# A change to a kernel

A Trainium2 kernel in raw Bass. Each change is traced through the code before it is run; then its result is given, and at the end why.

## The inputs

From the reference program:

~~~python
D_MODEL = 1024
BATCH = 1
SEQ = 1024
DEPTH = 1
N_MIXERS = 2
N_META = 16
CHUNK = 64
FRONT_PAD = CHUNK - N_META
MLSTM_HEADS = 4
MLSTM_DQK = 128
MLSTM_DV = 256
GLA_HEADS = 4
GLA_DK = 128
GLA_DV = 256
GLA_GATE_RANK = 16
GLA_TAU = 16.0
N_GROUPS = 4
EXPERTS_PER_GROUP = 8
N_EXPERTS = N_GROUPS * EXPERTS_PER_GROUP
TOP_K = 2
D_EXPERT = 512
MOE_BLOCK = 128
DEEPNORM_ALPHA = (2.0 * DEPTH) ** 0.25
DEEPNORM_BETA = (8.0 * DEPTH) ** -0.25
LN_EPS = 1e-5
NEG = -1e30
kernel_name = "hybrid_mlstm_gla_hier_moe_deepnorm"
~~~

The reference program's inputs, by name, type and shape:

~~~text
x: float32 [1, 1024, 1024]
meta_tokens: float32 [16, 1024]
l0_w_in: float32 [1024, 3080]
l0_b_gates: float32 [8]
l0_head_norm_w: float32 [1024]
l0_w_out: float32 [1024, 1024]
l0_ln1_g: float32 [1024]
l0_ln1_b: float32 [1024]
l0_w_group: float32 [1024, 4]
l0_b_group: float32 [4]
l0_w_router: float32 [1024, 32]
l0_b_router: float32 [32]
l0_w_gate: float32 [32, 1024, 512]
l0_w_up: float32 [32, 1024, 512]
l0_w_down: float32 [32, 512, 1024]
l0_ln2_g: float32 [1024]
l0_ln2_b: float32 [1024]
l1_w_in: float32 [1024, 3088]
l1_w_gate_up: float32 [16, 512]
l1_b_gate: float32 [512]
l1_head_norm_w: float32 [1024]
l1_w_out: float32 [1024, 1024]
l1_ln1_g: float32 [1024]
l1_ln1_b: float32 [1024]
l1_w_group: float32 [1024, 4]
l1_b_group: float32 [4]
l1_w_router: float32 [1024, 32]
l1_b_router: float32 [32]
l1_w_gate: float32 [32, 1024, 512]
l1_w_up: float32 [32, 1024, 512]
l1_w_down: float32 [32, 512, 1024]
l1_ln2_g: float32 [1024]
l1_ln2_b: float32 [1024]
~~~

## The kernel

This version passes the check below. Parts that the changes do not touch are left out, as marked.

~~~python
import concourse.bass as bass
from concourse import mybir
F32 = mybir.dt.float32
F32R = mybir.dt.float32r
BF16 = mybir.dt.bfloat16
I32 = mybir.dt.int32
U32 = mybir.dt.uint32
ALU = mybir.AluOpType
ACT = mybir.ActivationFunctionType
AX = mybir.AxisListType.X
P = 128
D = 1024
KC = D // P
NMETA = 16
T = 1024
NT = T // P
# ... lines 17 to 20 left out
DV = 256
QSCALE = DQ ** -0.5
ALPHA = 2.0 ** 0.25
EPS = 1e-5
NEG = -1e30
GROUPS = 4
PER_GROUP = 8
NE = 32
# ... lines 29 to 33 left out
ITEMS = NE + EXTRA
# ... lines 35 to 37 left out
K_TILES = ((0, 3), (3, 6), (6, 8))
# ... lines 39 to 53 left out
def build(nc, hcat, w_in, b_gates, head_norm_w, w_out, ln1_g, ln1_b, w_group, b_group, w_router,
# ... lines 55 to 60 left out
    ys = nc.dram_tensor("expert_rows", (2 * T, D), F32).ap()
# ... lines 62 to 64 left out
    offsets = {}
    def at(name, shape, dt=F32):
        n = 1
        for s in shape[1:]:
            n *= s
        t = nc.alloc_sbuf_tensor_at(name, list(shape), dt, offset=cursor[0])
        offsets[name] = cursor[0]
        cursor[0] += (n * (2 if dt == BF16 else 4) + 31) // 32 * 32
        assert cursor[0] <= nc.sbuf_usable_end, (name, cursor[0])
        return t
    ident = at("ident", [P, P])
    identb = at("identb", [P, P], BF16)
    maskb = at("maskb", [P, P], BF16)
# ... lines 78 to 84 stand in the diff
    hnw = at("hnw", [P, KC])
    wg_raw = at("wg_raw", [P, KC, 2 * H])
# ... lines 87 to 106 left out
    lst = at("lst", [P, 2, 6])
# ... lines 108 to 111 left out
    r_iota = at("r_iota", [P, P])
# ... lines 113 to 119 left out
    wts = at("wts", [P, NT, 2])
    fsum = at("fsum", [P, NT, 2])
    fneg = at("fneg", [P, NT])
    fsq = at("fsq", [P, NT])
    fvar = at("fvar", [P, NT])
    frs = at("frs", [P, NT])
    ftmp = at("ftmp", [P, NT])
# ... lines 127 to 157 left out
    vext = [at(f"vext{i}", [P, H, DV + 1]) for i in range(2)]
# ... lines 159 to 171 left out
    r_kn = at("r_kn", [P, 4, NT, 2])
    r_eq = at("r_eq", [P, NT, 2, EXTRA], BF16)
    def over(t, name, shape, dt=F32):
        return nc.alloc_sbuf_tensor_at(name, list(shape), dt, offset=offsets[t])
# ... lines 176 to 188 left out
    xg = [at(f"xg{i}", [P, D]) for i in range(2)]
# ... lines 190 to 195 left out
    yt = [at(f"yt{i}", [P, D]) for i in range(2)]
    tix = [at(f"tix{i}", [P, 1], I32) for i in range(2)]
    dix = [at(f"dix{i}", [P, 1], I32) for i in range(2)]
# ... lines 199 to 218 left out
    r_g4 = at("r_g4", [P, NT, GROUPS])
    r_s = at("r_s", [P, 4, NT])
    cursor[0] = offsets["qsT"]
# ... lines 222 to 225 left out
    assert cursor[0] <= offsets["r_kn"]
    cursor[0] = offsets["qsT"]
    r_ohrx = at("r_ohrx", [P, NT, 2, P], BF16)
    cursor[0] = offsets["qsT"]
    r_pr = at("r_pr", [P, NT, 2, NE], BF16)
    r_c8 = at("r_c8", [P, NT, 2, 8])
    assert cursor[0] <= offsets["r_kn"]
    hh = [over(("raw1", "whi0")[n // 4], f"hh{n}", [P, 4, D])[:, n % 4, :] for n in range(NT)]
# ... lines 234 to 242 stand in the diff
    N_BANK = (4, 5)
    U_BANK = (6, 7)
    Z_BANK = (0, 1, 4, 5)
    LIST_COLS = slice(0, NE)
    RANK_COLS = slice(64, 64 + NE)
    COUNT_COLS = slice(128, 128 + NE)
    CC_COLS = slice(384, 384 + NL)
# ... lines 250 to 259 left out
    e_lo = [sem(f"e_lo{k}") for k in range(3)]
# ... lines 261 to 267 left out
    tix_ready = [sem(f"tix_ready{s}") for s in range(2)]
    dix_ready = [sem(f"dix_ready{s}") for s in range(2)]
    scattered = [sem(f"scattered{s}") for s in range(2)]
    rows_landed = [sem(f"rows_landed{n}") for n in range(NT)]
    names = """wg_in small_in xm_landed ln1_in consts xT_mm x_hi x_lo wg_hi wg_lo wo_hi wo_lo grow_mm grow_cp
        gtok_mm g_cols g_logs b_mm aT_mm m_rows mb_mm g_arg gate_exp
        wi_arg wi_exp cm_split wi_split cm_in wi_in hi_done lo_done unit_mm unit_cp
        v_mm v_cp ones_ready kx_mm ks_done ksm_done e_mm ew_done s_mm sw_done b_row_mm qs_done n_mm num_done
        u_mm c_done rs_done nn_done gated_done ot_mm o_hi o_lo y_mm z_done h1_done h1_scale h1_mm ht_mm ht_cp lg_mm lg_done
# ... lines 277 to 283 stand in the diff
    down_w = w_down.rearrange("e (p k) n -> e p (k n)", k=FC)
# ... lines 285 to 300 left out
    def _(sp):
# ... lines 302 to 348 left out
        def load_expert(j, e, k, parts=range(2)):
            src = (gate_w, up_w, down_w)[k]
            for p in parts:
                wait(sp, e_lo[k], j * 2 + (p - 1))
                half = src[e, :, halves(p)] if isinstance(e, int) else src[bass.ds(e, 1), :, halves(p)].rearrange("e p n -> p (e n)")
# ... lines 354 to 362 left out
        sp.dma_start(wgr[:, :, 0:GROUPS], w_group.rearrange("(p k) n -> p k n", k=KC)).then_inc(N["ln1_in"], 16)
# ... lines 364 to 369 stand in the diff
            sp.wait_ge(stored[s], units_stored(s, UNITS - 1))
# ... lines 371 to 374 left out
        for c in range(2, NT):
            load_qk(c)
            load_o(c)
            if c == 5:
                sp.wait_ge(N["cc_out"], 16)
                sp.dma_start(cgb[:].rearrange("p a n -> p (a n)"), cc_dram.rearrange("(o a) n -> o (a n)", o=1).to_broadcast([P, 2 * NL])).then_inc(N["cc_in"], 16)
# ... lines 381 to 401 left out
        pairs_m1 = sp.value_load(npm1[0:1, 0:1], min_val=NE // 2 - 1, max_val=ITEMS // 2 - 1)
        def expert_of(j):
            return sp.value_load(eidx[0:1, bass.ds(j, 1)], min_val=0, max_val=NE - 1)
        with sp.Fori(3, pairs_m1) as i:
# ... lines 406 to 411 left out
        j = pairs_m1 * 2 + 1
# ... lines 413 to 415 left out
        sp.wait_ge(N["g_mm"], pairs_m1 * 4 + 4)
# ... lines 417 to 440 stand in the diff
        g = nc.gpsimd
        g.memset(ident[:], 0.0)
# ... lines 443 to 450 left out
        g.affine_select(out=ident[:], in_=ident[:], compare_op=ALU.not_equal, fill=1.0, base=0, pattern=[[-1, P]], channel_multiplier=1).then_inc(N["consts"], 1)
# ... lines 452 to 455 left out
        g.affine_select(out=selpos[:], in_=selpos[:], compare_op=ALU.not_equal, fill=1.0, base=0, pattern=[[-1, H], [0, P]], channel_multiplier=1)
# ... lines 457 to 463 stand in the diff
        g.iota(r_thr[:].bitcast(I32), [[P, 8]], base=P, channel_multiplier=0)
        pool.drain()
        g.tensor_copy(r_iota[:], r_iota[:].bitcast(I32))
        g.tensor_copy(r_val0[:], r_val0[:].bitcast(I32))
        g.tensor_copy(r_val1[:], r_val1[:].bitcast(I32))
        g.tensor_copy(r_thr[:], r_thr[:].bitcast(I32)).then_inc(N["consts"], 1)
        def store(u):
# ... lines 471 to 475 left out
            else:
                t0, t1 = ((0, 4), (4, 8))[a] if kind == "q" else K_TILES[a]
                dst = qk_rows[t0:t1, 0 if kind == "q" else 1, :, b, :].rearrange("n d t -> d n t")
                pool.dma_start(dst, stage[s][:, 0:(t1 - t0) * P].rearrange("d (n t) -> d n t", t=P)).then_inc(stored[s], 16)
# ... lines 480 to 483 left out
        pool.wait_ge(N["lo_done"], lo_count(4))
# ... lines 485 to 497 stand in the diff
                g.tensor_copy(rows, tokrow[:, bass.ds(j, 1)]).then_inc(tix_ready[b], 2)
                pool.wait_ge(N["xgT_mm"], (j - 1) * 2)
                pool.wait_ge(tix_ready[b], j - b + 2)
# ... lines 501 to 523 stand in the diff
        pool.wait_ge(N["routed_n"], 1)
        pool.wait_ge(N["routed_x"], 1)
        pairs_m2 = pool.value_load(npm1[0:1, 2:3], min_val=NE // 2 - 2, max_val=ITEMS // 2 - 2)
        with pool.Fori(STATIC // 2, pairs_m2) as i:
# ... lines 528 to 535 stand in the diff
        def hi_count_part(g, part):
            act.wait_ge(raw_landed[g % 2], 16 * (g // 2 + g % 2))
            c = halves(part)
            a.activation(whi[g % 2][:, c], raw[g % 2][:, c], ACT.Copy).then_inc(N["hi_done"], 1)
# ... lines 540 to 542 left out
        def hi_first(part):
            act.wait_ge(first_landed[part], 16)
            c = slice(part * 1024, (part + 1) * 1024)
            a.activation(whi[0][:, c], raw[0][:, c], ACT.Copy).then_inc(N["hi_done"], 1)
        def wo_hi(q, ks_):
            act.wait_ge(out_landed[q], 16)
            act.wait_ge(N["v_mm"], len(VU) - 1 + q)
            for k in ks_:
                c = slice(k * 512, (k + 1) * 512)
                a.activation(whi[q][:, c], raw_out[q][:, c], ACT.Copy, scale=hnw[:, k:k + 1]).then_inc(N["wo_hi"], 1)
        def x_hi(n):
            for q in (2 * n, 2 * n + 1):
                half = q % 2
                act.wait_ge(N["xT_mm"], q + 1)
                a.activation(xhi[:, 4 * half:4 * half + 4, tile_cols(n)], ps[4 + q % 4][:].rearrange("p (k t) -> p k t", k=4), ACT.Copy).then_inc(N["x_hi"], 1)
        def x_hi_meta():
            act.wait_ge(N["xT_mm"], 2 * NT + 1)
            a.activation(xhl[:, :, 0:NMETA], ps[4][:, 0:KC * NMETA].rearrange("p (k t) -> p k t", k=KC), ACT.Copy)
            a.activation(xhi[:, :, 0:NMETA], ps[4][:, 0:KC * NMETA].rearrange("p (k t) -> p k t", k=KC), ACT.Copy).then_inc(N["x_hi"], 1)
        def evac(u):
# ... lines 563 to 568 left out
            elif kind == "q":
                a.activation(stage[s][:], ps[s][:], ACT.Copy, scale=QSCALE).then_inc(N["unit_cp"], 1)
            else:
# ... lines 572 to 575 left out
                a.activation(stage[s][:, 0:w - m0], ps[s][:, m0:w], ACT.Copy).then_inc(N["unit_cp"], 1)
# ... lines 577 to 581 left out
        a.activation(wg16[:, :, 0:2 * H], wg_raw[:], ACT.Copy).then_inc(N["wg_hi"], 1)
# ... lines 583 to 590 left out
        for u in range(NT, UNITS):
# ... lines 592 to 594 left out
            if u == Q0 - 1:
                act.wait_ge(N["g_cols"], 1)
                a.activation(gtmp[:], glf[:], ACT.Exp, scale=-1.0).then_inc(N["g_logs"], 1)
# ... lines 598 to 603 left out
            if u == K0 + 2:
                act.wait_ge(N["wi_arg"], 1)
                a.activation(wi[:], wi[:], ACT.Exp).then_inc(N["wi_exp"], 1)
            if u == K0 + 4:
                act.wait_ge(N["g_arg"], 1)
                a.activation(gexp[:], garg[:], ACT.Exp)
                a.activation(wprev[:], warg[:], ACT.Exp).then_inc(N["gate_exp"], 1)
        hi(5)
        def v_evac(i):
            m, q = VU[i]
            act.wait_ge(N["v_mm"], i + 1)
            if m == NT:
                act.wait_ge(N["cm_in"], 48)
                act.wait_ge(N["wi_in"], 48)
                a.activation(vext[1][0:2 * NMETA, 2 * q:2 * q + 2, 0:DV], ps[V_BANK[q]][0:2 * NMETA, :].rearrange("p (h d) -> p h d", h=2), ACT.Copy).then_inc(N["v_cp"], 1)
            else:
                wait(act, N["u_mm"], 4 * m if m else 0)
                a.activation(vext[m % 2][:, 2 * q:2 * q + 2, 0:DV], ps[V_BANK[q]][:].rearrange("p (h d) -> p h d", h=2), ACT.Copy).then_inc(N["v_cp"], 1)
# ... lines 622 to 632 left out
        def gated_hi(c):
            for q in range(2):
                act.wait_ge(N["ot_mm"], 2 * c + q + 1)
                a.activation(xhi[:, 4 * q:4 * q + 4, tile_cols(c)], ps[U_BANK[q]][:].rearrange("p (k t) -> p k t", k=4), ACT.Copy).then_inc(N["o_hi"], 1)
        def copies(c):
            wait(act, N["gated_done"], c)
            for h in range(H):
                act.wait_ge(N["n_mm"], 4 * c + h + 1)
                a.activation(num[:, h, :], ps[N_BANK[h % 2]][:, 0:DV + 1], ACT.Copy).then_inc(N["num_done"], 1)
        def logit_constants():
            act.wait_ge(N["cc_mm"], 1)
            a.activation(ccs[:], ps[N_BANK[0]][0:2, CC_COLS], ACT.Copy).then_inc(N["cc_cp"], 1)
# ... lines 645 to 677 left out
        def z_T(i):
            for q in range(2):
# ... lines 680 to 683 left out
                a.activation(h1T[:, 4 * q:4 * q + 4, :], ps[U_BANK[q]][:].rearrange("p (k t) -> p k t", k=4), ACT.Copy).then_inc(N["ht_cp"], 1)
        def hi_expert(j, k, p):
            wait(act, ex_landed[k][p], j * 16 + 16)
            if k == 0:
                wait(act, N["g_mm"], j * 2 + (p - 1))
# ... lines 689 to 692 left out
            a.activation(whi[k][:, halves(p)], raw_e[k][:, halves(p)], ACT.Copy).then_inc(e_hi[k], 1)
        def xg_hi(j, b):
            for q in range(2):
                wait(act, N["xgT_mm"], j * 2 + (q + 1))
                if q == 0:
                    wait(act, N["u2_mm"], j * 2 - 2)
                a.activation(xghi[b][:, 4 * q:4 * q + 4, :].rearrange("p k t -> p (k t)"), ps[q][:], ACT.Copy).then_inc(N["xg_hi"], 1)
        def silu(j):
            wait(act, N["g_mm"], j * 2 + 2)
            wait(act, N["gu_done"], j)
            a.activation(sg[:], ps[2][:], ACT.Silu).then_inc(N["silu_done"], 1)
        def hidden_hi(j):
            wait(act, N["guT_mm"], j + 1)
            wait(act, N["y2_mm"], j * 3)
            a.activation(ghi[:].rearrange("p k t -> p (k t)"), ps[4][:], ACT.Copy).then_inc(N["g_hi"], 1)
        def y_out(j, b, q):
            if q == 0:
                wait(act, scattered[b], (j - b) * 8)
            wait(act, N["y2_mm"], j * 3 + (1 + 2 * q))
            a.activation(yt[b][:, q * 512:(q + 1) * 512], ps[5 + q][:], ACT.Copy).then_inc(N["y_cp"], 1)
# ... lines 713 to 719 left out
        for q in range(2):
            act.wait_ge(N["h1_mm"], q + 1)
            a.activation(z1[1][:, q * 512:(q + 1) * 512], ps[Z_BANK[2 + q]][:], ACT.Copy).then_inc(N["h1_done"], 1)
        act.wait_ge(N["h1_done"], NT + 1)
        act.dma_start(h1_dram[T - P:T, :], z1[1][:]).then_inc(h1_stored[1], 16)
# ... lines 725 to 730 stand in the diff
        hi_expert(1, 0, 0)
        xg_hi(1, 1)
        hi_expert(1, 0, 1)
# ... lines 734 to 752 stand in the diff
                silu(j + 1)
            if ahead == 2:
                hi_expert(j + 2, 0, 1)
# ... lines 756 to 762 stand in the diff
            if ahead:
# ... lines 764 to 767 left out
        pairs_m1 = act.value_load(npm1[0:1, 0:1], min_val=NE // 2 - 1, max_val=ITEMS // 2 - 1)
        with act.Fori(3, pairs_m1) as i:
            item(i * 2, 0)
# ... lines 771 to 796 stand in the diff
        tt, ts, stt = v.tensor_tensor, v.tensor_scalar, v.scalar_tensor_tensor
        def rsqrt(y, x, tmp):
            ts(x, x, EPS, None, ALU.add)
            dve.drain()
            newton_rsqrt(y, x, tmp)
        def newton_rsqrt(y, x, tmp):
            ts(y.bitcast(I32), x.bitcast(I32), -0.5, float(0x5F3759DF), ALU.mult, ALU.add)
            dve.drain()
            for _ in range(3):
                tt(tmp, y, y, ALU.mult)
                dve.drain()
                stt(tmp, tmp, -0.5, x, ALU.mult, ALU.mult)
                dve.drain()
                stt(y, tmp, 1.5, y, ALU.add, ALU.mult)
                dve.drain()
# ... lines 812 to 831 left out
        def wo_lo(q, ks_):
            for k in ks_:
                dve.wait_ge(N["wo_hi"], KC * q + k + 1)
                c = slice(k * 512, (k + 1) * 512)
                stt(wlo[q][:, c], raw_out[q][:, c], hnw[:, k:k + 1], whi[q][:, c].bitcast(F32), ALU.mult, ALU.subtract).then_inc(N["wo_lo"], 1)
        def x_lo(n):
            for q in (2 * n, 2 * n + 1):
                half = q % 2
                dve.wait_ge(N["x_hi"], q + 1)
                cols = (slice(None), slice(4 * half, 4 * half + 4), tile_cols(n))
                tt(xlo[cols], ps[4 + q % 4][:].rearrange("p (k t) -> p k t", k=4), xhi[cols].bitcast(F32), ALU.subtract).then_inc(N["x_lo"], 1)
# ... lines 843 to 870 left out
        stt(glf[:], gts[:, :, H:2 * H], -1.0, gts[:, :, H:2 * H], ALU.mult, ALU.max).then_inc(N["g_cols"], 1)
        lo(2)
        dve.wait_ge(N["g_logs"], 1)
        ts(gtmp[:], gtmp[:], 1.0, None, ALU.add).then_inc(N["g_cols"], 1)
        dve.wait_ge(N["g_logs"], 2)
        stt(glf[:], gts[:, :, H:2 * H], 0.0, gtmp[:], ALU.min, ALU.subtract).then_inc(N["g_cols"], 1)
# ... lines 877 to 898 left out
        tt(wi[:].rearrange("p (n t) -> p n t", t=P), mcar[:, 1:NG].unsqueeze(2).to_broadcast([H, NT, P]), cm[:, 1:, :], ALU.subtract).then_inc(N["wi_arg"], 1)
# ... lines 900 to 930 left out
        tt(ks[0:2 * NMETA], ps[F_BANK[0]][0:2 * NMETA, :].rearrange("p (h d) -> p h d", h=H), gtmp[0:2 * NMETA, 0, :].unsqueeze(2).to_broadcast([2 * NMETA, H, DQ]), ALU.mult).then_inc(N["ksm_done"], 1)
        dve.wait_ge(N["cm_in"], 48)
        for h in range(H):
            dve.wait_ge(N["u_mm"], h + 1)
            v.tensor_copy(cst[:, h, 0:DV], ps[U_BANK[h % 2]][:, 0:DV])
            ts(cst[:, h, DV:DV + 1], ps[U_BANK[h % 2]][:, DV:DV + 1], 0.5, None, ALU.mult).then_inc(N["c_done"], 1)
# ... lines 937 to 940 left out
        def scale_k(c):
            dve.wait_ge(N["kx_mm"], c + 2)
            dve.wait_ge(N["u_mm"], 4 * c + 4)
            tt(ks[:], ps[F_BANK[0]][:].rearrange("p (h d) -> p h d", h=H), gexp[:, 1, 1 + c, :].unsqueeze(2).to_broadcast([P, H, DQ]), ALU.mult).then_inc(N["ks_done"], 1)
# ... lines 945 to 948 left out
        def head_norm(c):
# ... lines 950 to 963 left out
            mean = bmv[:, :, 0:1].rearrange("p h o -> p (h o)")
# ... lines 965 to 975 left out
        def gated_lo(c):
            for q in range(2):
                dve.wait_ge(N["o_hi"], 2 * c + q + 1)
                cols = (slice(None), slice(4 * q, 4 * q + 4), tile_cols(c))
# ... lines 980 to 986 left out
        def residual(i, q):
# ... lines 988 to 993 left out
            stt(z1[i % 2][:, s], hres[i % 2][:, s], ALPHA, ps[Z_BANK[(2 * i + q) % 4]][:], ALU.mult, ALU.add).then_inc(N["z_done"], 1)
# ... lines 995 to 1016 left out
        def shift(i):
            b = i % 2
            stt(h1t[b][:], h1t[b][:], lmv[:, b, 2:3], b1[:], ALU.mult, ALU.add).then_inc(N["h1_done"], 1)
# ... lines 1020 to 1025 left out
        def logit_terms():
            dve.wait_ge(N["cc_in"], 16)
            dve.wait_ge(N["ln1_in"], 16 * 8)
            dve.wait_ge(N["ones_ready"], 1)
            dve.wait_ge(N["n_mm"], 4 * NT)
            dve.wait_ge(N["consts"], 3)
# ... lines 1032 to 1036 left out
        def choice(i):
            b, row = i % 2, lg[:, i, :]
            dve.wait_ge(N["lg_mm"], i + 1)
            stt(row, cgb[:, 0, :], lmv[:, b, 0:1], ps[F_BANK[0]][:, 0:NL], ALU.mult, ALU.add).then_inc(N["lg_done"], 1)
# ... lines 1041 to 1058 left out
            tt(r_a[:, i, :], r_oh[:, i, 0, :], r_oh[:, i, 1, :], ALU.add).then_inc(N["r_hot"], 1)
# ... lines 1060 to 1071 left out
        def slots(i):
# ... lines 1073 to 1077 left out
            tt(r_ohr[i % 2][:], iota_s, r_rank[:, i, :].unsqueeze(2).to_broadcast([P, 2, P]), ALU.is_equal).then_inc(N["r_slot"], 1)
# ... lines 1079 to 1103 left out
        def item_list():
# ... lines 1105 to 1112 left out
            ts(npm1[:, 2:3], npm1[:, 0:1], -1.0, None, ALU.add).then_inc(N["routed_n"], 1)
# ... lines 1114 to 1123 left out
        def past_128_items():
# ... lines 1125 to 1127 left out
            tt(base, base, over_c, ALU.add)
            dve.drain()
            stt(item_x, over_c, 1.0, base, ALU.min, ALU.mult)
            dve.drain()
            tt(r_eq[:].rearrange("p n k j -> p (n k) j"), r_iota[:, 1:EXTRA + 1].unsqueeze(1).to_broadcast([P, 2 * NT, EXTRA]),
               item_x.unsqueeze(2).to_broadcast([P, 2 * NT, EXTRA]), ALU.is_equal)
        def past_128_values():
            dve.drain()
            tt(r_rhsx[0], r_eq[:], r_val0[:].unsqueeze(1).unsqueeze(3).to_broadcast([P, NT, 2, EXTRA]), ALU.mult)
            tt(r_rhsx[1], r_eq[:], r_val1[:].unsqueeze(2).unsqueeze(3).to_broadcast([P, NT, 2, EXTRA]), ALU.mult)
        def past_128_slots(half):
            slot = pairs(r_kn[:, 2])
            m = slice(half * NT, half * NT + NT)
            tt(r_ohrx[:].rearrange("p n k s -> p (n k) s")[:, m, :], r_iota[:].unsqueeze(1).to_broadcast([P, NT, P]), slot[:, m].unsqueeze(2).to_broadcast([P, NT, P]), ALU.is_equal).then_inc(N["rx_done"], 1)
        def rows_past_128():
            dve.wait_ge(N["rx_mm"], 1)
# ... lines 1144 to 1152 stand in the diff
            dve.drain()
            tt(r_s[:, 2, :], r_s[:, 2, :], r_s[:, 3, :], ALU.mult)
            dve.drain()
# ... lines 1156 to 1169 stand in the diff
            weigh(c)
            if c < NT - 1:
# ... lines 1172 to 1228 left out
        ts(inverse_diag[:], ident[:], lmv[:, 1, 2:3], None, ALU.mult).then_inc(N["h1_scale"], 1)
        choice(NT - 1)
        marks(NT - 1)
        def lo_expert(j, k, p):
            wait(dve, e_hi[k], j * 2 + (p + 1))
            tt(wlo[k][:, halves(p)], raw_e[k][:, halves(p)], whi[k][:, halves(p)].bitcast(F32), ALU.subtract).then_inc(e_lo[k], 1)
        slots(NT - 1)
        so_far(NT - 1)
        dve.drain()
# ... lines 1238 to 1243 stand in the diff
                s = slice(4 * q, 4 * q + 4)
                tt(xglo[b][:, s, :].rearrange("p k t -> p (k t)"), ps[q][:], xghi[b][:, s, :].rearrange("p k t -> p (k t)").bitcast(F32), ALU.subtract).then_inc(N["xg_lo"], 1)
# ... lines 1246 to 1250 left out
            wait(dve, N["g_hi"], j + 1)
            tt(glo[:].rearrange("p k t -> p (k t)"), ps[4][:], ghi[:].rearrange("p k t -> p (k t)").bitcast(F32), ALU.subtract).then_inc(N["g_lo"], 1)
# ... lines 1253 to 1258 stand in the diff
            lo_expert(0, 2, p)
        lo_expert(1, 0, 0)
        xg_lo(1, 1)
        lo_expert(1, 0, 1)
        def item(j, b, ahead=2):
            times_up(j)
            if ahead:
# ... lines 1266 to 1273 stand in the diff
                lo_expert(j + 1, 1, 1)
# ... lines 1275 to 1303 left out
        pairs_m1 = dve.value_load(npm1[0:1, 0:1], min_val=NE // 2 - 1, max_val=ITEMS // 2 - 1)
        with dve.Fori(6, pairs_m1) as i:
            item(i * 2, 0)
            item(i * 2 + 1, 1)
# ... lines 1308 to 1361 stand in the diff
    def _(pe):
# ... lines 1363 to 1369 left out
        def x_T(n):
            pe.wait_ge(xt_landed[n % 2], 16 * (n // 2 + 1))
            xv = xt[n % 2][:].rearrange("p (m k) -> p k m", k=KC)
            for half in range(2):
                q = 2 * n + half
                wait(pe, N["x_lo"], q - 3)
                for k in range(4):
                    last = t.transpose(ps[4 + q % 4][:, k * P:(k + 1) * P], xv[:, 4 * half + k, :], ident[:])
# ... lines 1378 to 1439 left out
        def logit_constants():
            pe.wait_ge(N["ln1_in"], 16 * 8)
            pe.wait_ge(N["ones_ready"], 1)
# ... lines 1443 to 1449 left out
        pe.wait_ge(N["consts"], 1)
# ... lines 1451 to 1465 left out
        pe.wait_ge(N["consts"], 2)
# ... lines 1467 to 1701 left out
        pe.wait_ge(N["counted"], 1)
        t.matmul(ps[U_BANK[1]][:, COUNT_COLS], onesb[:], r_acum[:, NT, :], start=True, stop=True).then_inc(N["cnt_mm"], 1)
        def rows_T(j, b):
# ... lines 1705 to 1707 left out
            for q in range(2):
                for k in range(4):
                    last = t.transpose(ps[q][:, k * P:(k + 1) * P], xv[:, 4 * q + k, :], ident[:])
                last.then_inc(N["xgT_mm"], 1)
        def up_or_gate(j, b, k, bank, done, chunks=range(KC)):
            wh = whi[k][:].rearrange("p (k n) -> p k n", k=KC)
            wl = wlo[k][:].rearrange("p (k n) -> p k n", k=KC)
            for kk in chunks:
                if kk % 4 == 0:
                    wait(pe, e_lo[k], j * 2 + (kk // 4 + 1))
                last = mm3(ps[bank][:], xghi[b][:, kk, :], xglo[b][:, kk, :], wh[:, kk, :], wl[:, kk, :], kk == 0, kk == KC - 1)
                if kk % 4 == 3:
                    last.then_inc(done, 1)
# ... lines 1721 to 1740 left out
        def down(j):
            wait(pe, N["g_lo"], j + 1)
            wait(pe, N["y_cp"], j * 2)
            wh = whi[2][:].rearrange("p (k n) -> p k n", k=FC)
            wl = wlo[2][:].rearrange("p (k n) -> p k n", k=FC)
            for q in range(2):
                c = slice(q * 512, (q + 1) * 512)
                for k in range(FC):
                    if q == 0 and k % 2 == 0:
                        wait(pe, e_lo[2], j * 2 + (k // 2 + 1))
# ... lines 1751 to 1770 left out
        pe.wait_ge(e_lo[0], 1)
        awake(U_BANK[0], 8)
        pe.wait_ge(e_lo[0], 2)
# ... lines 1774 to 1781 left out
        pairs_m1 = pe.value_load(npm1[0:1, 0:1], min_val=NE // 2 - 1, max_val=ITEMS // 2 - 1)
        with pe.Fori(6, pairs_m1) as i:
            item(i * 2, 0)
            item(i * 2 + 1, 1)
        item(pairs_m1 * 2, 0, ahead=1)
# ... lines 1787 to 1815 stand in the diff
        "b_router", "w_gate", "w_up", "w_down", "ln2_g", "ln2_b"]
def kernel(x, meta_tokens, **params):
# ... lines 1818 to 1822 left out
    rows = np.concatenate([np.asarray(meta_tokens), x[0]])
    arrays = {"hcat": rows}
    args = [nc.dram_tensor("hcat", rows.shape, F32, kind="ExternalInput").ap()]
# ... lines 1826 to 1828 left out
    out = nc.dram_tensor("out", (T, D), F32, kind="ExternalOutput").ap()
# ... lines 1830 to 1832 left out
~~~

## The check

Each version is built for the chip and then run in the instruction-level simulator with its race detector on. The run must end, and the outputs must be finite and agree with the reference within bounds. A version can fail by a data race, a semaphore race, a deadlock, NaN or inf, wrong values, a read of memory that it has not written, or a refusal by the build. The simulator fills memory that was never written with NaN and refuses most reads of bytes that still belong to an earlier tile.

## Change 1, to the kernel above

~~~diff
--- before.py
+++ after.py
@@ -78,7 +78,7 @@
     upto = at("upto", [P, P])
     beforeb = at("beforeb", [P, P], BF16)
     onesb = at("onesb", [P, P], BF16)
-    ones = at("ones", [P, 2])
+    ones = at("ones", [P, 4])
     sel = at("sel", [3 * H, H, P], BF16)
     cm_rows = at("cm_rows", [3 * H, NT, P], BF16)
     wi_rows = at("wi_rows", [3 * H, NT, P], BF16)
@@ -234,9 +234,19 @@
     yy = [over(("raw_up", "raw_down", "whi1", "wlo1")[n // 2], f"yy{n}", [P, 2, 2, D])[:, n % 2] for n in range(NT)]
     ln2_gb = over("wlo0", "ln2_gb", [P, 2, D])
     g2, b2 = ln2_gb[:, 0, :], ln2_gb[:, 1, :]
-    diags = nc.alloc_sbuf_tensor_at("diags", [P, 11, P], F32, offset=offsets["wlo0"] + 2 * D * 4)
-    BY_PE = (1, 3, 4, 6, 7)
-    SUM_BANK = {1: (0, 1), 3: (2, 3), 4: (4, 7), 6: (5, 6), 7: (0, 1)}
+    fstd = over("lst", "fstd", [P, NT])
+    BY_PE = (4, 5, 6, 7)
+    diags = nc.alloc_sbuf_tensor_at("diags", [P, 1 + 2 * len(BY_PE), P], F32, offset=offsets["wlo0"] + 2 * D * 4)
+    SUM_BANK = {4: (0, 1), 5: (2, 3), 6: (4, 7), 7: (5, 6)}
+    LAST_BANK = {0: (0, 1), 1: (2, 3), 2: (4, 7), 3: (5, 6)}
+    EARLY = 4
+    TOKEN_TILE = tuple((n + EARLY) % NT for n in range(NT))
+    FSCALED = (1, 2, 3, 7)
+    ALPHA_READY, WEIGHT_READY = 4, {4: 6, 5: 9, 6: 11, 7: 13}
+    last_hot = over("xg0", "last_hot", [P, EARLY, P])
+    last_cols = over("xg1", "last_cols", [P, 8])
+    last_w = nc.alloc_sbuf_tensor_at("last_w", [P, 3, EARLY], F32, offset=offsets["xg1"] + 64)
+    clear = over("r_kn", "clear", [P, 256])
     ps = [nc.alloc_psum_tensor(f"bank{i}", [P, 512], F32) for i in range(8)]
     V_BANK = (0, 1)
     F_BANK = (2, 3)
@@ -277,7 +287,7 @@
         cc_mm cc_cp cc_out cc_in wg_scaled r_hot rk_mm r_slot list_mm counted cnt_mm routed routed_n
         rx_done rx_mm routed_x w_arg w_exp pool_passed
         xgT_mm xg_hi xg_lo g_mm silu_done u2_mm gu_done guT_mm g_hi g_lo y2_mm y_cp
-        ln2_in f_scaled diag_in second_landed f_mm f_sum f_mean f_sq f_out out_stored""".split()
+        ln2_in f_scaled diag_in second_landed f_mm f_cp f_mean f_sq f_out out_stored""".split()
     N = {n: sem(n) for n in names}
     gate_w = w_gate.rearrange("e (p k) n -> e p (k n)", k=KC)
     up_w = w_up.rearrange("e (p k) n -> e p (k n)", k=KC)
@@ -364,6 +374,9 @@
         sp.dma_start(wgr[:, :, GPAD:], w_router.rearrange("(p k) n -> p k n", k=KC)).then_inc(N["ln1_in"], 16)
         sp.dma_start(bgr[:, 0:GROUPS], vec(b_group, P)).then_inc(N["ln1_in"], 16)
         sp.dma_start(bgr[:, GPAD:], vec(b_router, P)).then_inc(N["ln1_in"], 16)
+        sp.wait_ge(N["ones_ready"], 1)
+        for n in range(EARLY):
+            sp.dma_start(ys[2 * TOKEN_TILE[n] * P:2 * (TOKEN_TILE[n] + 1) * P, :].rearrange("(p a) (r c) -> p (a r) c", a=2, c=256), clear[:].unsqueeze(1).to_broadcast([P, 8, 256])).then_inc(rows_landed[n], 16)
         sp.wait_ge(N["lo_done"], lo_count(5))
         sp.dma_start(raw_out[0][:].rearrange("p (k n) -> p k n", k=KC), w_out[:, 0:512].rearrange("(p k) n -> p k n", k=KC)).then_inc(out_landed[0], 16)
         for s in range(3):
@@ -417,24 +430,31 @@
         sp.dma_start(g2, vec(ln2_g, P)).then_inc(N["ln2_in"], 16)
         sp.dma_start(b2, vec(ln2_b, P)).then_inc(N["ln2_in"], 16)
         for n in range(NT):
-            t0 = n * P
+            t0 = TOKEN_TILE[n] * P
+            if n < EARLY:
+                sp.wait_ge(rows_landed[n], 16)
             sp.dma_start(hh[n], h1_dram[t0:t0 + P, :]).then_inc(rows_landed[n], 16)
-        for s in range(2):
-            sp.wait_ge(scattered[s], pairs_m1 * 16 + 16)
-        for n in range(NT):
+        sp.wait_ge(scattered[0], pairs_m1 * 16 + 16)
+        sp.wait_ge(scattered[1], pairs_m1 * 16)
+        for n in range(EARLY):
+            sp.wait_ge(e_lo[1 + n // 2], pairs_m1 * 4 + 4)
+            sp.wait_ge(rows_landed[n], 32)
+            t0 = TOKEN_TILE[n] * P
+            sp.dma_start(yy[n].rearrange("p a d -> p (a d)"), ys[2 * t0:2 * (t0 + P), :].rearrange("(p a) d -> p (a d)", a=2)).then_inc(rows_landed[n], 16)
+        sp.wait_ge(scattered[1], pairs_m1 * 16 + 16)
+        for n in range(EARLY, NT):
             sp.wait_ge(rows_landed[n], 16)
-        for k in range(2):
-            sp.dma_start(yy[0][:, k, :], ys[0:2 * P, :].rearrange("(p a) d -> a p d", a=2)[k]).then_inc((rows_landed[0], N["second_landed"])[k], 16)
-        for n in range(1, NT):
-            t0 = n * P
+            t0 = TOKEN_TILE[n] * P
             sp.dma_start(yy[n].rearrange("p a d -> p (a d)"), ys[2 * t0:2 * (t0 + P), :].rearrange("(p a) d -> p (a d)", a=2)).then_inc(rows_landed[n], 16)
         for n in range(NT - 1):
             sp.wait_ge(N["f_out"], n + 1)
-            sp.dma_start(out[n * P:(n + 1) * P, :], yy[n][:, 0, :]).then_inc(N["out_stored"], 16)
+            t0 = TOKEN_TILE[n] * P
+            sp.dma_start(out[t0:t0 + P, :], yy[n][:, 0, :]).then_inc(N["out_stored"], 16)
+        t0 = TOKEN_TILE[NT - 1] * P
         for q in range(2):
             sp.wait_ge(N["f_out"], NT + q)
             c = slice(q * 512, (q + 1) * 512)
-            sp.dma_start(out[T - P:T, c], yy[NT - 1][:, 0, c]).then_inc(N["out_stored"], 16)
+            sp.dma_start(out[t0:t0 + P, c], yy[NT - 1][:, 0, c]).then_inc(N["out_stored"], 16)
         sp.wait_ge(N["out_stored"], 16 * (NT + 1))
     @block.gpsimd
     def _(pool):
@@ -457,7 +477,8 @@
         for i in range(3):
             g.affine_select(out=sel[:], in_=sel[:], compare_op=ALU.not_equal, fill=1.0, base=-H * i, pattern=[[-1, H], [0, P]], channel_multiplier=1)
             pool.drain()
-        g.memset(ones[:], 1.0).then_inc(N["consts"], 1)
+        g.memset(ones[:, 2:4], EPS)
+        g.memset(ones[:, 0:2], 1.0).then_inc(N["consts"], 1)
         g.iota(r_iota[:].bitcast(I32), [[1, P]], base=0, channel_multiplier=0)
         g.iota(r_val0[:].bitcast(I32), [[1, 2]], base=1, channel_multiplier=2)
         g.iota(r_val1[:].bitcast(I32), [[2 * P, NT]], base=0, channel_multiplier=0)
@@ -485,13 +506,16 @@
         g.memset(wgr[:, :, GROUPS:GPAD], 0.0)
         g.memset(bgr[:, GROUPS:GPAD], NEG)
         for b in range(2):
-            last = g.memset(vext[b][:, :, DV:DV + 1], 1.0)
-        last.then_inc(N["ones_ready"], 1)
-        last_token, last_row = pool.to_reg(T - 1), pool.to_reg(2 * T - 1)
+            g.memset(vext[b][:, :, DV:DV + 1], 1.0)
+        g.memset(clear[:], 0.0).then_inc(N["ones_ready"], 1)
+        last_token, last_row, last_late = pool.to_reg(T - 1), pool.to_reg(2 * T - 1), pool.to_reg(2 * (T - EARLY * P) - 1)
         def gather(j, b):
             if isinstance(j, int):
                 rows = tokrow[:, j:j + 1]
                 wait(pool, N["xgT_mm"], (j - 1) * 2 if j > 1 else 0)
+                if j in (4, 5):
+                    g.memset(xg[b][:], 0.0).then_inc(tix_ready[b], 2)
+                    pool.wait_ge(tix_ready[b], STATIC + 4)
             else:
                 rows = tix[b][:]
                 pool.wait_ge(gathered[b], (j - b) * 8)
@@ -501,23 +525,25 @@
                 pool.sem_inc(N["pool_passed"], 1)
             g.indirect_dma_start(xg[b][:], None, h1_dram[0:T, :], bass.IndirectOffsetOnAxis(rows.bitcast(U32), 0),
                                  bounds_check=last_token, oob_is_err=False).then_inc(gathered[b], 16)
-        def scatter(j, b):
+        def scatter(j, b, rows=2 * T, bound=None):
             jj = slice(j, j + 1) if isinstance(j, int) else bass.ds(j, 1)
             wait(pool, scattered[b], (j - b) * 8)
             g.tensor_copy(dix[b][:], dstrow[:, jj]).then_inc(dix_ready[b], 2)
             wait(pool, N["y_cp"], j * 2 + 2)
             wait(pool, dix_ready[b], j - b + 2)
             pool.sem_inc(N["pool_passed"], 1)
-            g.indirect_dma_start(ys[0:2 * T, :], bass.IndirectOffsetOnAxis(dix[b][:].bitcast(U32), 0), yt[b][:], None,
-                                 bounds_check=last_row, oob_is_err=False).then_inc(scattered[b], 16)
+            g.indirect_dma_start(ys[0:rows, :], bass.IndirectOffsetOnAxis(dix[b][:].bitcast(U32), 0), yt[b][:], None,
+                                 bounds_check=last_row if bound is None else bound, oob_is_err=False).then_inc(scattered[b], 16)
         STATIC = 12
         for s in range(2):
-            pool.sem_inc(tix_ready[s], STATIC + 4)
+            pool.sem_inc(tix_ready[s], STATIC + 2)
         for s in range(2):
             pool.wait_ge(h1_stored[s], 16 * (NT // 2))
         pool.wait_ge(N["routed"], 1)
         for j in range(4):
             gather(j, j % 2)
+        for n in range(EARLY):
+            pool.wait_ge(rows_landed[n], 16)
         for j in range(STATIC):
             scatter(j, j % 2)
             gather(4 + j, j % 2)
@@ -528,8 +554,9 @@
             for b in range(2):
                 scatter(i * 2 + b, b)
                 gather(i * 2 + (4 + b), b)
-        for j in range(4):
+        for j in range(3):
             scatter(pairs_m2 * 2 + j, j % 2)
+        scatter(pairs_m2 * 2 + 3, 1, 2 * (T - EARLY * P), last_late)
     @block.scalar
     def _(act):
         a = nc.scalar
@@ -725,6 +752,9 @@
         for p in range(2):
             hi_expert(0, 1, p)
         hi_expert(0, 2, 0)
+        act.wait_ge(N["w_arg"], 1)
+        a.activation(r_g4[:], r_g4[:], ACT.Exp)
+        a.activation(r_s[:, 1, :], r_s[:, 0, :], ACT.Exp).then_inc(N["w_exp"], 1)
         xg_hi(0, 0)
         a.activation(ftmp[:, 0:1], ones[:, 0:1], ACT.Silu)
         hi_expert(0, 2, 1)
@@ -734,19 +764,23 @@
         silu(0)
         def scale_rows(tiles):
             for n in tiles:
-                act.wait_ge(rows_landed[n], 16)
+                act.wait_ge(rows_landed[n], 32)
                 a.activation(hh[n], hh[n], ACT.Copy, scale=ALPHA).then_inc(N["f_scaled"], 1)
+        def weight_diagonals(tiles):
+            for n in tiles:
+                for k in range(2):
+                    a.activation(diags[:, 1 + 2 * BY_PE.index(n) + k, :], ident[:], ACT.Copy, scale=wts[:, TOKEN_TILE[n], k:k + 1]).then_inc(N["f_scaled"], 1)
         def item(j, b, ahead=2):
             if ahead:
                 hi_expert(j + 1, 1, 0)
                 hi_expert(j + 1, 1, 1)
             if not ahead:
-                scale_rows((0, 2))
+                scale_rows((0,))
             hidden_hi(j)
             if not ahead:
-                act.wait_ge(N["w_arg"], 1)
-                a.activation(r_g4[:], r_g4[:], ACT.Exp)
-                a.activation(r_s[:, 1, :], r_s[:, 0, :], ACT.Exp).then_inc(N["w_exp"], 1)
+                scale_rows((1, 2))
+                a.activation(diags[:, 0, :], ident[:], ACT.Copy, scale=ALPHA).then_inc(N["f_scaled"], 1)
+                weight_diagonals((4,))
             if ahead == 2:
                 hi_expert(j + 2, 0, 0)
             if ahead:
@@ -756,7 +790,7 @@
                 xg_hi(j + 2, b)
             y_out(j, b, 0)
             if not ahead:
-                scale_rows((5,))
+                scale_rows((3,))
             if ahead:
                 hi_expert(j + 1, 2, 0)
             y_out(j, b, 1)
@@ -771,26 +805,33 @@
             item(i * 2 + 1, 1)
         item(pairs_m1 * 2, 0, ahead=1)
         item(pairs_m1 * 2 + 1, 1, ahead=0)
-        def squares(n, done):
-            act.wait_ge(N["f_mean"], done)
+        def squares(n):
+            act.wait_ge(N["f_mean"], n + 1)
             a.activation(yy[n][:, 0, :], hh[n], ACT.Square, bias=fneg[:, n:n + 1], accum_out=fsq[:, n:n + 1]).then_inc(N["f_sq"], 1)
         def sums_out(n):
             for q in range(2):
-                act.wait_ge(N["f_mm"], 2 * BY_PE.index(n) + q + 1)
-                a.activation(hh[n][:, q * 512:(q + 1) * 512], ps[SUM_BANK[n][q]][:], ACT.Copy, accum_out=fsum[:, n, q:q + 1]).then_inc(N["f_sum"], 1)
-        squares(0, 1)
-        sums_out(1)
-        squares(2, 2)
-        squares(1, 3)
-        sums_out(3)
-        squares(3, 4)
-        squares(5, 5)
+                act.wait_ge(N["f_mm"], 1 + 2 * EARLY + 2 * BY_PE.index(n) + q + 1)
+                a.activation(hh[n][:, q * 512:(q + 1) * 512], ps[SUM_BANK[n][q]][:], ACT.Copy, accum_out=fsum[:, n, q:q + 1]).then_inc(N["f_cp"], 1)
+        def deviations(cols):
+            act.drain()
+            a.activation(fstd[:, cols], fsq[:, cols], ACT.Sqrt, bias=ones[:, 2:3], scale=1.0 / D).then_inc(N["f_sq"], 1)
+        weight_diagonals((5, 6, 7))
+        squares(0)
+        a.activation(fstd[:, 0:1], ones[:, 0:1], ACT.Sqrt)
+        squares(1)
+        squares(2)
         sums_out(4)
-        squares(4, 6)
+        squares(3)
+        deviations(slice(0, 4))
+        squares(4)
+        sums_out(5)
+        squares(5)
+        deviations(slice(4, 6))
         sums_out(6)
-        squares(6, 7)
+        squares(6)
         sums_out(7)
-        squares(7, 8)
+        squares(7)
+        deviations(slice(6, 8))
     @block.vector
     def _(dve):
         v = nc.vector
@@ -1144,9 +1185,10 @@
             v.memset(r_big[:], 1e6)
             dve.drain()
             token_rows(U_BANK[1], slice(0, EXTRA), NE).then_inc(N["routed_x"], 1)
-        def expert_weights():
+        def weight_arguments():
             tt(r_g4[:], lg[:, :, 0:GROUPS], r_gv[:, :, 0:1].to_broadcast([P, NT, GROUPS]), ALU.subtract)
             tt(r_s[:, 0, :], r_tv[:, :, 1], r_tv[:, :, 0], ALU.subtract).then_inc(N["w_arg"], 1)
+        def expert_weights():
             dve.wait_ge(N["w_exp"], 1)
             red(r_s[:, 2, :], r_g4[:], ALU.add)
             ts(r_s[:, 3, :], r_s[:, 1, :], 1.0, None, ALU.add)
@@ -1156,14 +1198,26 @@
             v.reciprocal(wts[:, :, 0], r_s[:, 2, :])
             dve.drain()
             tt(wts[:, :, 1], wts[:, :, 0], r_s[:, 1, :], ALU.mult)
-        def weight_diagonals(j):
-            dve.drain()
-            dve.wait_ge(N["g_mm"], j * 2 + 2)
-            ts(diags[:, 0, :], ident[:], ALPHA, None, ALU.mult)
-            for i, n in enumerate(BY_PE):
-                for k in range(2):
-                    last = ts(diags[:, 1 + 2 * i + k, :], ident[:], wts[:, n, k:k + 1], None, ALU.mult)
+        def last_tokens(j):
+            dve.wait_ge(tix_ready[1], j + 1)
+            dve.wait_ge(dix_ready[1], j + 1)
+            dve.wait_ge(N["xgT_mm"], j * 2 + 2)
+            v.tensor_copy(last_cols[:, 0:1], tix[1][:])
+            v.tensor_copy(last_cols[:, 1:2], dix[1][:])
+            dve.drain()
+            stt(last_cols[:, 3:4], last_cols[:, 0:1], -2.0, last_cols[:, 1:2], ALU.mult, ALU.add)
+            dve.drain()
+            ts(last_cols[:, 2:3], last_cols[:, 3:4], -1.0, 1.0, ALU.mult, ALU.add)
+            for n in range(EARLY):
+                last = ts(last_hot[:, n, :], r_iota[:], float(TOKEN_TILE[n] * P), last_cols[:, 0:1], ALU.add, ALU.is_equal)
             last.then_inc(N["diag_in"], 1)
+        def last_weights():
+            dve.wait_ge(N["f_mm"], 1)
+            for k in range(2):
+                tt(last_w[:, k, :], ps[5][:, 0:2 * EARLY].rearrange("p (n k) -> p k n", k=2)[:, k, :], wts[:, NT - EARLY:NT, k], ALU.mult)
+            dve.drain()
+            tt(last_w[:, 2, :], last_w[:, 0, :], last_w[:, 1, :], ALU.add).then_inc(N["diag_in"], 1)
+            dve.drain()
         for c in range(NT):
             if c:
                 head_norm(c - 1)
@@ -1238,6 +1292,7 @@
         dve.sem_inc(N["counted"], 1)
         dve.wait_ge(N["list_mm"], NT)
         token_rows(F_BANK[1], LIST_COLS, 0).then_inc(N["routed"], 1)
+        weight_arguments()
         def xg_lo(j, b):
             for q in range(2):
                 wait(dve, N["xg_hi"], j * 2 + (q + 1))
@@ -1253,6 +1308,7 @@
         for p in range(2):
             lo_expert(0, 0, p)
         lo_expert(0, 1, 0)
+        expert_weights()
         xg_lo(0, 0)
         lo_expert(0, 1, 1)
         for p in range(2):
@@ -1266,8 +1322,7 @@
                 lo_expert(j + 1, 1, 0)
             hidden_lo(j)
             if not ahead:
-                expert_weights()
-                weight_diagonals(j)
+                last_tokens(j)
             if isinstance(j, int) and j == 11:
                 rows_past_128()
             if ahead:
@@ -1308,54 +1363,72 @@
         item(pairs_m1 * 2, 0, ahead=1)
         item(pairs_m1 * 2 + 1, 1, ahead=0)
         def expert_sum(n):
-            dve.wait_ge(N["f_scaled"], (0, 2, 5).index(n) + 1)
-            dve.wait_ge(rows_landed[n], 32)
-            stt(hh[n], yy[n][:, 0, :], wts[:, n, 0:1], hh[n], ALU.mult, ALU.add)
-            dve.drain()
-            if n == 0:
-                dve.wait_ge(N["second_landed"], 16)
-            stt(hh[n], yy[n][:, 1, :], wts[:, n, 1:2], hh[n], ALU.mult, ALU.add, accum_out=fsum[:, n, 0:1])
-            dve.drain()
-            ts(fneg[:, n:n + 1], fsum[:, n, 0:1], -1.0 / D, None, ALU.mult).then_inc(N["f_mean"], 1)
+            dve.wait_ge(N["f_scaled"], FSCALED[n])
+            dve.wait_ge(rows_landed[n], 48)
+            stt(hh[n], yy[n][:, 0, :], wts[:, TOKEN_TILE[n], 0:1], hh[n], ALU.mult, ALU.add)
+            dve.drain()
+            stt(hh[n], yy[n][:, 1, :], wts[:, TOKEN_TILE[n], 1:2], hh[n], ALU.mult, ALU.add)
+        def mean(n):
+            ts(fneg[:, n:n + 1], fsum[:, n, 0:1], fsum[:, n, 1:2], -1.0 / D, ALU.add, ALU.mult).then_inc(N["f_mean"], 1)
+        def last_rows(n):
+            for q in range(2):
+                c = slice(q * 512, (q + 1) * 512)
+                dve.wait_ge(N["f_mm"], 1 + 2 * n + q + 1)
+                stt(hh[n][:, c], ps[LAST_BANK[n][q]][:], last_w[:, 2, n:n + 1], hh[n][:, c], ALU.mult, ALU.add, accum_out=fsum[:, n, q:q + 1])
+            dve.drain()
+            mean(n)
         def mean_by_pe(n):
-            dve.wait_ge(N["f_sum"], 2 * BY_PE.index(n) + 2)
-            ts(fneg[:, n:n + 1], fsum[:, n, 0:1], fsum[:, n, 1:2], -1.0 / D, ALU.add, ALU.mult).then_inc(N["f_mean"], 1)
+            dve.wait_ge(N["f_cp"], 2 * BY_PE.index(n) + 2)
+            mean(n)
         def centred(n):
             dve.drain()
             stt(yy[n][:, 1, :], hh[n], fneg[:, n:n + 1], g2, ALU.add, ALU.mult)
-        def spread(m):
-            cols = slice(m, m + 4)
-            dve.wait_ge(N["f_sq"], m + 4)
+        def spread(cols, counted):
+            dve.wait_ge(N["f_sq"], counted - 1)
             ts(fvar[:, cols], fsq[:, cols], 1.0 / D, EPS, ALU.mult, ALU.add)
-            dve.drain()
-            newton_rsqrt(frs[:, cols], fvar[:, cols], ftmp[:, cols])
+            dve.wait_ge(N["f_sq"], counted)
+            v.reciprocal(frs[:, cols], fstd[:, cols])
+            dve.drain()
+            tt(ftmp[:, cols], frs[:, cols], frs[:, cols], ALU.mult)
+            dve.drain()
+            stt(ftmp[:, cols], ftmp[:, cols], -0.5, fvar[:, cols], ALU.mult, ALU.mult)
+            dve.drain()
+            stt(frs[:, cols], ftmp[:, cols], 1.5, frs[:, cols], ALU.add, ALU.mult)
+            dve.drain()
         def final(n, c=slice(0, D)):
             stt(yy[n][:, 0, c], yy[n][:, 1, c], frs[:, n:n + 1], b2[:, c], ALU.mult, ALU.add).then_inc(N["f_out"], 1)
+        expert_sum(0)
+        expert_sum(1)
+        last_weights()
+        expert_sum(2)
+        last_rows(0)
         dve.wait_ge(N["ln2_in"], 32)
-        expert_sum(0)
         centred(0)
-        expert_sum(2)
-        mean_by_pe(1)
+        expert_sum(3)
+        last_rows(1)
+        centred(1)
+        last_rows(2)
         centred(2)
-        centred(1)
-        mean_by_pe(3)
+        last_rows(3)
         centred(3)
-        expert_sum(5)
-        spread(0)
+        mean_by_pe(4)
+        centred(4)
+        spread(slice(0, 4), 5)
         final(0)
         final(1)
-        mean_by_pe(4)
-        centred(4)
+        mean_by_pe(5)
         centred(5)
         final(2)
         final(3)
+        spread(slice(4, 6), 8)
+        final(4)
         mean_by_pe(6)
         centred(6)
+        final(5)
         mean_by_pe(7)
         centred(7)
-        spread(4)
-        for n in range(4, NT - 1):
-            final(n)
+        spread(slice(6, 8), 11)
+        final(6)
         for q in range(2):
             final(NT - 1, slice(q * 512, (q + 1) * 512))
     @block.tensor
@@ -1787,29 +1860,34 @@
         item(pairs_m1 * 2 + 1, 1, ahead=0)
         def residual_in(n):
             pe.wait_ge(rows_landed[n], 16)
+            pe.wait_ge(N["f_mean"], n - EARLY + 1)
             for q in range(2):
                 t.matmul(ps[SUM_BANK[n][q]][:], diags[:, 0, :], hh[n][:, q * 512:(q + 1) * 512], start=True, stop=False)
         def experts_in(n):
+            pe.wait_ge(N["f_scaled"], WEIGHT_READY[n])
             pe.wait_ge(rows_landed[n], 32)
             for q in range(2):
                 for k in range(2):
                     last = t.matmul(ps[SUM_BANK[n][q]][:], diags[:, 1 + 2 * BY_PE.index(n) + k, :], yy[n][:, k, q * 512:(q + 1) * 512], start=False, stop=k == 1)
                 last.then_inc(N["f_mm"], 1)
+        def last_in(n):
+            for q in range(2):
+                t.matmul(ps[LAST_BANK[n][q]][:], last_hot[:, n, :], yt[1][:, q * 512:(q + 1) * 512], start=True, stop=True).then_inc(N["f_mm"], 1)
         pe.wait_ge(N["diag_in"], 1)
-        residual_in(1)
-        residual_in(3)
-        pe.wait_ge(scattered[1], pairs_m1 * 16 + 16)
-        residual_in(4)
+        pe.wait_ge(N["y_cp"], pairs_m1 * 4 + 3)
+        for n in range(EARLY):
+            last = t.matmul(ps[5][:, 2 * n:2 * n + 2], last_hot[:, n, :], last_cols[:, 2:4], start=True, stop=True)
+        last.then_inc(N["f_mm"], 1)
         pe.wait_ge(N["y_cp"], pairs_m1 * 4 + 4)
-        pe.wait_ge(rows_landed[0], 32)
-        residual_in(6)
-        experts_in(1)
-        experts_in(3)
-        pe.wait_ge(N["f_sum"], 2)
-        residual_in(7)
-        experts_in(4)
-        experts_in(6)
-        experts_in(7)
+        last_in(0)
+        last_in(1)
+        last_in(2)
+        pe.wait_ge(N["diag_in"], 2)
+        last_in(3)
+        pe.wait_ge(N["f_scaled"], ALPHA_READY)
+        for n in range(EARLY, NT):
+            residual_in(n)
+            experts_in(n)
     block.__exit__(None, None, None)
     dma_ok.__exit__(None, None, None)
 _INS = ["w_in", "b_gates", "head_norm_w", "w_out", "ln1_g", "ln1_b", "w_group", "b_group", "w_router",
~~~

### Trace

1. Hunks in order.
 - `ones` grows to 4 columns.
 - New overlays: `fstd` on `lst`, `last_hot` on `xg0`, `last_cols`/`last_w` on `xg1`, `clear` on `r_kn`. `diags` shrinks to 9 blocks; `SUM_BANK` and `LAST_BANK` are set; `TOKEN_TILE` is 4..7, 0..3.
 - `f_sum` becomes `f_cp`.
 - SP: zeroes four tiles of `ys`, loads early `yy`, stores by permuted tiles.
 - Pool: EPS memset, `clear` memset, `xg` memset at gathers 4 and 5, last scatter bounded.
 - ACT: weight Exps moved early; diagonals, means and Sqrt at the tail.
 - DVE: `last_tokens`, `last_weights`, `last_rows`, new `spread`.
 - PE: `last_in`, reordered sums.

2. Overlay sizes. `xg0` has 4096 bytes per partition; `last_hot` takes 4*128*4 = 2048. `last_cols` takes 32 bytes of `xg1`, and `last_w` starts at 64 and takes 48. `fstd` takes 32 of the 48 bytes of `lst`. `diags` starts 8192 bytes into `wlo0` and takes 9*512 = 4608, less than the 11 blocks before. `clear` takes 1024 bytes: `r_kn` is 256, and the rest covers `r_eq`, which is 32*EXTRA bytes. EXTRA is left out, so whether `clear` ends inside `r_eq`, and what lies after it, is not settled.

3. Zeroing `ys`. View `"(p a) (r c) -> p (a r) c"`: rows of 1024 split into 4*256, two rows per p, so 8 pieces of 256; the broadcast source is `[P, 8, 256]`. Shapes agree. SP waits `ones_ready`, which the memset of `clear` now increments. Does that wait close a cycle? Pool reaches it after `lo_count(4)`; SP waited next for `lo_count(5)` anyway. The pool stores that precede are left out in part; no printed line makes them need SP's later loads.

4. Does anything write `r_kn`/`r_eq` while the DMA still reads `clear`? Pool waits `rows_landed[n]` 16 for four n before any `scatter`, so gather 4 and every item from 4 on follow the zeroing. The overflow code that writes `r_eq` is called from left-out lines; `rows_past_128` is at j == 11. If the calls lie at item 4 or later the order holds; a write before that would rest on an unseen line.

5. `rows_landed` counts. Early tiles: 16 zeroing, 32 `hh`, 48 `yy`; SP waits 16 before the `hh` load and 32 before the `yy` load, so no two increments are in flight. `scale_rows` waits 32 and `expert_sum` 48. Late tiles: `hh` 16, `yy` 32, matching `residual_in` and `experts_in`. Closed.

6. Early `yy` lands in `raw_up` and `raw_down`. Items number 2*pairs_m1+2, each with two halves, so `e_lo[1]`, `e_lo[2]` at pairs_m1*4+4 is the last read of these buffers. `scattered[1]` at pairs_m1*16 is the penultimate odd scatter, and `scattered[0]` is full. Can the last scatter meet the early read in `ys`? It targets `ys[0:1024]` with bound 1023, tokens 0..511; early tiles are tokens 512..1023. Disjoint.

7. Gather memsets. `tix_ready[b]` starts at 14, the memset makes 16 and Pool waits 16 before the DMA. For j=4, `xgT_mm` >= 6 covers item 2, the last reader of `xg0`; j=5 waits 8, covering item 3. First dynamic gather, j=16: copy makes 18, wait 16-0+2 = 18. Middle, j=21: wait 22, four more copies than 14+... recounted: `tix_ready[1]` is 16 before j=17, 18 after it, 20 after 19, 22 after 21. Agrees. Last odd j: `last_tokens` waits j+1, the same value.

8. Could `last_tokens` deadlock? `dix_ready[1]` reaches j+1 once Pool has issued scatter j-1, which needs `y_cp` of item j-1, and scatter j-2 has finished. Neither needs DVE past `last_tokens`. The copy of `dix[1]` precedes the wait for item j's `y_cp`. Closed.

9. Values. `dstrow - 2*token` gives k, so columns 2:4 are (1-k, k). `last_hot[row, t]` is 1 where the token equals tile base plus t. A single expert gets a token once, so one row matches at most. Are unused rows of `yt[1]` NaN times zero? The memsets at j=4 and 5 make `xg` zero or a real row thereafter, so those outputs stay finite. Drains stand between the copies, the subtraction and the scalar uses, as the Trainium skill's VectorE page demands for same-engine read-after-write. The `xgT_mm` wait frees both `xg` buffers first.

10. PE banks. The mask matmul writes `ps[5]` after `y_cp` pairs_m1*4+3, the ACT copy of q=0 in the last item. Its four starts use disjoint columns; per the Trainium skill on PSUM, `first_mm` clears bits and not data, so earlier columns survive. `last_in(0..2)` uses 0,1,2,3,4,7 after `y_cp` +4. `last_in(3)` uses 5,6 after `diag_in` 2, which follows the DVE read of `ps[5]`. `residual_in(4)` reuses 0,1 after `f_mean` 1, and `residual_in(7)` reuses 5,6 after `f_mean` 4: each follows the corresponding `last_rows`. No bank conflict.

11. Counts. `f_mm`: 1 mask, 2..9 `last_in`, 10..17 sums; `last_rows` waits 1+2n+q+1, `sums_out(4)` waits 10 and 11, `sums_out(7)` 16 and 17. `f_scaled`: row 0 → 1, rows 1,2 → 3, alpha → 4, weights 4 → 6, row 3 → 7, then 9, 11, 13. All tables agree. `f_sq`: 4 squares, then 5; 7, then 8; 10, then 11: `spread` waits agree.

12. Tail cycle? ACT does `sums_out(4)` before `squares(3)`; PE needs only `f_mean` 1 and tile 4's loads. DVE gets `mean(3)` without `f_sq`. `spread(0:4)` needs deviation 5, which ACT reaches without `mean(4)`. `squares(4)` needs mean 5, issued before that spread. `sums_out(6)` needs `f_mean` 3. No cycle. `hh0` is drained by the end of `last_weights` before `last_rows(0)`; `hh3` by `last_rows(1)`.

13. Moved Exps. `weight_arguments` increments `w_arg` after `routed`; ACT waits it before `xg_hi(0, 0)`. DVE waits `w_exp` after `lo_expert(0, 1, 0)`, whose ACT half was issued earlier. `wts` then precedes `xg_lo`, whose matmuls and `g_mm` ACT waits long before its diagonals. Where `r_g4` lies among the left-out neighbours is not shown; r_g4 is declared after routing buffers, which does not prove freedom.

14. `ones` users in left-out lines could take `ones[:]`; the printed ones slice. EPS is written before the memset that increments `consts`. `spread` does 1/sqrt plus one Newton step: frs*(1.5 - 0.5*fvar*frs²), correct. `mean` reads `fsum` after a drain or `f_cp`.

15. Weighing: no printed line yields a fault. The riskiest new access is the early read of `ys` beside the last scatter, closed by `2 * (T - EARLY * P), last_late` and by adding the missing rows through `last_rows`. What remains is the unseen extent around `clear` (steps 2 and 4) and the early lifetime of `r_g4`; either could be a data race. A pass is expected.

Verdict before the run: it passes the check (chance of passing: 76 in 100).

### Result

The version passed the check. It also gave the right result on a Trainium2 chip.

## Why change 1 passed

A near version read memory that it had not written, or went out of bounds:

~~~text
RuntimeError: Attempt to read data for sbuf tensor clear_226 (id: 183) accessed memory that's uninitialized
~~~

From that version to this one (the hunks that bear on the fault; 9 others are left out):

~~~diff
--- before.py
+++ after.py
@@ -374,6 +375,7 @@
         sp.dma_start(bgr[:, 0:GROUPS], vec(b_group, P)).then_inc(N["ln1_in"], 16)
         sp.dma_start(bgr[:, GPAD:], vec(b_router, P)).then_inc(N["ln1_in"], 16)
+        sp.wait_ge(N["ones_ready"], 1)
         for n in range(EARLY):
-            sp.dma_start(ys[2 * n * P:2 * (n + 1) * P, :].rearrange("(p a) (r c) -> p (a r) c", a=2, c=256), clear[:].unsqueeze(1).to_broadcast([P, 8, 256])).then_inc(rows_landed[n], 16)
+            sp.dma_start(ys[2 * TOKEN_TILE[n] * P:2 * (TOKEN_TILE[n] + 1) * P, :].rearrange("(p a) (r c) -> p (a r) c", a=2, c=256), clear[:].unsqueeze(1).to_broadcast([P, 8, 256])).then_inc(rows_landed[n], 16)
         sp.wait_ge(N["lo_done"], lo_count(5))
         sp.dma_start(raw_out[0][:].rearrange("p (k n) -> p k n", k=KC), w_out[:, 0:512].rearrange("(p k) n -> p k n", k=KC)).then_inc(out_landed[0], 16)
@@ -503,8 +507,7 @@
         g.memset(bgr[:, GROUPS:GPAD], NEG)
         for b in range(2):
-            last = g.memset(vext[b][:, :, DV:DV + 1], 1.0)
-        g.memset(clear[:], 0.0)
-        last.then_inc(N["ones_ready"], 1)
-        last_token, last_row = pool.to_reg(T - 1), pool.to_reg(2 * T - 1)
+            g.memset(vext[b][:, :, DV:DV + 1], 1.0)
+        g.memset(clear[:], 0.0).then_inc(N["ones_ready"], 1)
+        last_token, last_row, last_late = pool.to_reg(T - 1), pool.to_reg(2 * T - 1), pool.to_reg(2 * (T - EARLY * P) - 1)
         def gather(j, b):
             if isinstance(j, int):
~~~

SP now reads `clear` by DMA into `ys` in the middle of its weight loads, while Pool fills `clear` on another engine. Two lines keep this right: `sp.wait_ge(N["ones_ready"], 1)` before the zeroing loop, and `g.memset(clear[:], 0.0).then_inc(N["ones_ready"], 1)`, which puts the increment on the memset that fills the source.

The near version has neither. No printed wait stands between the `bgr` loads and its zeroing DMAs. Its increment is `last.then_inc(N["ones_ready"], 1)`, attached to the `vext` memset issued before the one on `clear`. The message names `clear_226` and calls the memory uninitialized, so a DMA read it before the memset.

The wait alone, with the increment left on `last`, would not cover the `clear` memset; that combination was not run. The deciding rule comes from the code and the Trainium skill: engines run unsynchronized, and an increment attached to an instruction fires on its completion. The other differing lines printed here, `TOKEN_TILE` among them, do not order this access.

The same zeroing is then ordered before the scatters by Pool's `pool.wait_ge(rows_landed[n], 16)`. The passing version was run in the simulator and also gave the right result on a chip.

The trace in hindsight. The forecast was right. Step 3 holds the deciding line, "SP waits `ones_ready`, which the memset of `clear` now increments", but tests it only for a cycle; step 15 names the last scatter instead as the riskiest access.

Step 1 is false in "ACT: ... means": `mean(n)` is a DVE instruction writing `fneg`; ACT waits on `f_mean`. Step 9 overstates its source: the VectorE page names a semaphore or an intervening op for a same-engine read-after-write, not a drain. Step 12 is false in "PE needs only `f_mean` 1 and tile 4's loads": PE also waits for `f_scaled` 4 and 6, which ACT issues before `sums_out(4)`, so the finding of no cycle stands. The counts recomputed agree: `f_mm` 1, 2..9, 10..17; `f_sq` 5, 8, 11; `f_scaled` up to 13; `tix_ready` 16, 18, 22.

Steps 2, 3, 4, 13 and 14 leaned on left-out lines. The simulator pass shows no race or wrong value from `clear`'s extent, `r_g4`'s early use or the wider `ones`; the unseen sizes stay unread.

To carry over. When a change adds a DMA that reads a buffer another engine fills, check that the issuing queue waits first, and that the awaited increment covers that very fill, for example by sitting on it, on a later compute instruction of the engine that fills it, or on or behind an explicit drain of that engine, rather than on an instruction issued before it.
